# A change to a kernel

A Trainium2 kernel in raw Bass. Each change is traced through the code before it is run; then its result is given, and at the end why.

## The inputs

From the reference program:

~~~python
D_MODEL = 1024
BATCH = 1
SEQ = 256
DEPTH = 2
N_EVEN = (DEPTH + 1) // 2
N_ODD = DEPTH // 2
HEAD_DIM = 64
ATT_HEADS = D_MODEL // (2 * HEAD_DIM)
ATT_WIDTH = ATT_HEADS * HEAD_DIM
ROPE_DIM = HEAD_DIM // 4
ROPE_THETA = 500000.0
DILATED_BRANCHES = ((128, 1), (512, 4), (2048, 16))
ATT_BLOCK = 128
NEG_INF = -1e30
SSM_WIDTH = D_MODEL - ATT_WIDTH
SSM_GROUP = 16
SSM_GROUPS = SSM_WIDTH // SSM_GROUP
SSM_STATE = 64
EVEN_IN = 3 * ATT_WIDTH + SSM_WIDTH
LRU_WIDTH = D_MODEL
LRU_BLOCKS = 4
LRU_BLOCK_DIM = LRU_WIDTH // LRU_BLOCKS
CONV_WIDTH = 4
RG_C = 8.0
FFN_HIDDEN = -(-8 * D_MODEL // (3 * 256)) * 256
NORM_EPS = 1e-6
GRID_W = 64
ROPE_THETA_2 = 10000.0
Q_BLOCK = 128
EPS = 1e-6
N_MIXERS = 2
N_MEM = 256
MEM_HEADS = 4
MEM_HEAD_DIM = 128
MEM_W = MEM_HEADS * MEM_HEAD_DIM
MLA_HEADS = 8
MLA_Q_RANK = 384
MLA_KV_RANK = 256
MLA_NOPE = 128
MLA_ROPE = 64
MLA_V = 128
MLA_IN_W = MLA_Q_RANK + MLA_KV_RANK + MLA_ROPE
GQA_HEADS = 8
GQA_KV_HEADS = 2
GQA_HEAD_DIM = 128
def setup_inputs(seed=0):
    out = dict(first_inputs(seed))
    for name, value in second_inputs(seed + 1).items():
        if name != "x":
            out[name + "_2"] = value
    return out
def setup_inputs(seed=0):
    import zlib
    import numpy as np
    out = dict(_drawn_inputs(seed))
    spreads = {}
    factors = {'s5_a_re': 8.0,
     'rg_conv_b': 2.902,
     'rg_b_r': 8.0,
     'rg_b_i': 8.0,
     'mem_norm_2': 8.0,
     'norm_mix_2': 6.133,
     'memq_norm_2': 8.0,
     'memk_norm_2': 8.0,
     'mla_q_a_norm_2': 8.0,
     'mla_kv_a_norm_2': 8.0,
     'mla_q_norm_2': 8.0,
     'mla_k_norm_2': 8.0,
     'gqa_q_norm_2': 8.0,
     'gqa_k_norm_2': 8.0}
    for name, (base, spread) in spreads.items():
        noise = np.random.default_rng([zlib.crc32(name.encode()), seed]).standard_normal(out[name].shape)
        drawn = base * np.exp(spread * noise) if base else spread * noise
        out[name] = __import__('jax').numpy.asarray(drawn.astype(out[name].dtype))
    for name, factor in factors.items():
        out[name] = (out[name] * factor).astype(out[name].dtype)
    return out
~~~

## The kernel

This version passes the check below. Parts that the changes do not touch are left out, as marked.

~~~python
import numpy as np
import concourse.bass as bass
from concourse import mybir
from collections import namedtuple
from contextlib import ExitStack
F = 2816
CH = 2048
NR = 3
# ... lines 9 to 18 stand in the diff
    return ("mat", name, lead, k0, nk, tuple(cols))
def wide(name, lead, nkt):
# ... lines 21 to 23 left out
def ffn_chunks(gate, up, uo, down, lead):
    out = []
    def half(k, nk, g):
        return ("pair", gate, up, lead, k, nk, 256 * g, uo + 256 * g)
    for g in range(11):
        if g in SETS:
# ... lines 30 to 34 left out
        elif g - 1 not in SETS:
            out += [[half(0, 4, g)], [half(4, 4, g)]]
    for ci in range(11):
        k = 2 * ci
        if ci in FAST:
# ... lines 40 to 94 left out
def pack(inputs, order):
    out = np.zeros((len(order), 128, CH), np.float32)
    for n, pieces in enumerate(order):
        at = 0
        for pc in pieces:
# ... lines 100 to 103 left out
            elif pc[0] == "pair":
                _, gate, up, lead, k0, nk, cg, cu = pc
# ... lines 106 to 158 left out
    cs, sn = [], []
# ... lines 160 to 165 left out
def tables():
# ... lines 167 to 173 left out
    ident = np.eye(128, dtype=np.float32)
# ... lines 175 to 213 left out
def program(nc, A, PLAN, NCH):
    f32, f32r, i32 = mybir.dt.float32, mybir.dt.float32r, mybir.dt.int32
    ALU, ACT, AX = mybir.AluOpType, mybir.ActivationFunctionType, mybir.AxisListType
    MUL, ADD, SUB = ALU.mult, ALU.add, ALU.subtract
# ... lines 218 to 223 left out
    with top:
        S = Signals(*[top.enter_context(nc.semaphore("s_" + n)) for n in SIGNALS.split()])
# ... lines 226 to 228 left out
        X = sb("X", [128, 2, 1024])
        HTh, HTl = sb("HTh", [128, 8, 256], f32r), sb("HTl", [128, 8, 256], f32r)
        with ExitStack() as sc:
# ... lines 232 to 234 left out
            CQ_, _ = sb("CQ", [128, 16, 32]), sb("YAlgap", [128, 512])
# ... lines 236 to 248 left out
        QMT, ZA, ZB, ZC, ZD = shared(("QMT", [128, 4, 256]), *((f"Z{i}", [128, 2, 512]) for i in range(4)))
# ... lines 250 to 252 left out
        RAW = sb("RAW", [128, NR, CH])
        BC = sb("BC", [128, 1024])
        ident = sb("ident", [128, 128])
# ... lines 256 to 259 left out
        YG = sb("YG", [128, 2, 1024])
        JK = sb("JK", [128, 1024])
        PS = top.enter_context(nc.psum_tensor("PS", [128, 8, 512], f32))
# ... lines 263 to 268 left out
        def ffn_buffers(key):
            with ExitStack() as sc:
                scope.append(sc)
                TS = sb(key + "TS", [128, 4, 512])
                TH, SG = (TS[:, 2 * i:2 * i + 2, :].rearrange("p a (t c) -> p a t c", t=2) for i in range(2))
                out = [YBh, YBl, TH, SG, sb(key + "AN", [128, 2, 2, 256]), TS]
# ... lines 275 to 278 left out
        FB = [None] * 4
# ... lines 280 to 366 left out
        FFNS = ("ffn0", "ffn1", "ffn2", "ffn3")
# ... lines 368 to 371 left out
        def x_n(ed, t, half):
            return 4 * (ed - 1) + 2 * t + half + 1
# ... lines 374 to 379 left out
        def fold_n(f, g):
            return 11 * f + g + 1
        FAST_AT = [2 * a + j for a in SETS for j in (0, 1)] + [22 + ci for ci in FAST]
        FASTS = {PLAN[FFNS[f]][i]: len(FAST_AT) * f + n for f in range(4) for n, i in enumerate(FAST_AT)}
# ... lines 384 to 391 left out
        TR_ = YG[:, :, :].rearrange("p a (b c) -> p (a b) c", b=2)
        def halves(a, c, n, i):
            return a[:, c % n, :].rearrange("p (k h w) -> p k h w", k=2, h=2)[:, :, i, :]
        def set_n(f, a):
            return len(SETS) * f + SETS.index(a)
        def in_bank(g, b):
            return [h for h in range(g) if FOLD_BANK[h] == b][-1:]
# ... lines 399 to 406 left out
        def piece(c):
            return slice(512, CH) if c in FASTS else slice(0, CH)
# ... lines 409 to 420 left out
        def pe(e):
            def mm3(out, ah, al, bh, bl, start, stop, joined=False):
                e.matmul(out, ah, bh, start=start, stop=False, skip_group_check=joined)
                e.matmul(out, ah, bl, start=False, stop=False, skip_group_check=joined)
                return e.matmul(out, al, bh, start=False, stop=stop, skip_group_check=joined)
            def transp(out, src):
                p = src.shape[0]
                return e.transpose(out, src, ident[0:p, 0:p])
            def product(c, out, src, k, t, w, start, stop, joined=False):
                hi, lo = src
                ts = slice(128 * t, 128 * t + 128)
                return mm3(out, hi[:, k, ts], lo[:, k, ts], WH[:, c % NW, w], WL[:, c % NW, w], start, stop, joined)
            def four(b, src, jp, before=None):
                for j in range(2):
                    for t in range(2):
# ... lines 436 to 438 left out
                        tk = transp(PS[:, b, o:o + 128], src[:, t, 128 * (2 * jp + j):128 * (2 * jp + j) + 128])
                return tk
            def turn(ed, t, halves=(0, 1)):
                for j in halves:
                    if ed:
                        e.wait_ge(S.x, x_n(ed, t, j))
                    for i in range(4):
                        k = 4 * j + i
                        tk = transp(PS[:, 4 + 2 * t + j, 128 * i:128 * i + 128], X[:, t, 128 * k:128 * k + 128])
                    tk.then_inc(S.turn, 1)
            def edge_product(ed, c, out, t, k, w):
                ts = slice(128 * t, 128 * t + 128)
                e.wait_ge(S.hthi, htlo_n(ed, t, k))
                e.matmul(out, HTh[:, k, ts], WH[:, c % NW, w], start=k == 0, stop=False)
# ... lines 453 to 458 left out
            def first_edge():
# ... lines 460 to 484 left out
                tk.then_inc(S.used, 1)
# ... lines 486 to 502 left out
                tk.then_inc(S.used, 1)
# ... lines 504 to 525 left out
            def edge_mm(cs, per, N, banks, ed):
                edge_rows(cs, per, N, banks[0], ed)
                for k in range(8):
                    c, w = cs[k // per], slice((k % per) * N, (k % per + 1) * N)
                    tk = edge_product(ed, c, PS[:, banks[1], 0:N], 1, k, w)
                    if k % per == per - 1:
                        tk.then_inc(S.used, 1)
            def rows_mm(cs, per, nkt, N, src, banks, before=None, hook=None, off=0, keep=None, at=None):
                k = 0
                for ci, c in enumerate(cs):
                    rests_ready(e, c)
                    last = min(k + per, nkt) - 1
                    while k <= last:
# ... lines 539 to 544 left out
                        if k == last:
                            tk.then_inc(keep or S.used, 1)
# ... lines 547 to 584 left out
            def set_mm(f, a, cs, folds):
                n, m0 = set_n(f, a), 4 * FASTS[cs[0]]
                C11, C21 = BANKS[a]
# ... lines 588 to 632 left out
                add(C12, sum_of(0, 3), W(0, 3)).then_inc(S.used, 1)
                add(C12, sum_of(1, 3), W(1, 3)).then_inc(S.used, 1)
# ... lines 635 to 641 left out
                tk.then_inc(S.used, 1)
# ... lines 643 to 648 left out
                tk.then_inc(S.used, 1)
            def wide_mm(cs, ed, src_of, before, behind=None, at=0, f=None):
# ... lines 651 to 658 left out
                for ci, c in enumerate(cs[:-2]):
# ... lines 660 to 665 left out
                    for t in (1, 0) if fast and ci == 0 else (0, 1):
                        if fast and ci == t == 0:
                            e.wait_ge(S.ylo, fold_n(f, 8))
                        for k in (2 * ci, 2 * ci + 1):
                            tk = both(c, k, t)
                    tk.then_inc(S.used, 1)
                    if ci == at and behind:
                        behind()
                for t in range(2 if ed < 8 else 1):
                    for i in range(4):
# ... lines 676 to 679 left out
                        if f is not None and i == 0:
# ... lines 681 to 686 left out
                        if t == 1 and i % 2:
                            tk.then_inc(S.used, 1)
# ... lines 689 to 691 left out
            def last_rows(cs, src_of):
                n = len(cs)
                for half in range(2):
                    for i in range(4):
# ... lines 696 to 699 left out
                        if half and i % 2:
                            tk.then_inc(S.used, 1)
                    if half == 0:
                        tk.then_inc(S.fin, 1)
            def ffn(f, ed):
                cs = PLAN[FFNS[f]]
                AN = FB[f][4]
                def fold(g):
                    b = FOLD_BANK[g]
                    for h in in_bank(g, b):
                        e.wait_ge(S.ylo, fold_n(f, h))
                    for t in range(2):
                        e.wait_ge(S.an, gt_n(f, g, t))
                        for j in range(2):
                            o = j * 256 + t * 128
                            tk = transp(PS[:, b, o:o + 128], AN[:, g % 2, t, 128 * j:128 * j + 128])
                    tk.then_inc(S.fold, 1)
                def free(g, b):
                    for h in in_bank(g, b):
                        e.wait_ge(S.ylo, fold_n(f, h))
                    for h, t in [(h, BANKS[h].index(b)) for h in range(g) if b in BANKS[h]][-1:]:
                        e.wait_ge(S.an, gt_n(f, h, t))
                def group(g, folds=None):
                    for n, c in enumerate(cs[2 * g:2 * g + 2]):
                        if n and folds:
                            folds()
                        rests_ready(e, c)
                        for t, b in enumerate(BANKS[g]):
                            if n == 0:
                                free(g, b)
                            for k in range(4 * n, 4 * n + 4):
                                w = slice(512 * (k % 4), 512 * (k % 4) + 512)
                                tk = product(c, PS[:, b, :], (HTh, HTl), k, t, w, k == 0, k == 7)
                        tk.then_inc(S.used, 1)
                def two_folds(g):
                    fold(g)
# ... lines 736 to 747 stand in the diff
                e.wait_ge(S.pd, PD["AB_"])
                for ri in range(2):
                    for q in range(4):
                        tk = transp(PS[:, 6 + ri, 128 * q:128 * q + 128], AB[:, ri, 4 * q:4 * q + 4, :].rearrange("p j c -> p (j c)"))
# ... lines 752 to 793 left out
            def pairs(src, banks, ready):
                for jp in range(2):
                    four(banks[jp], src, jp, lambda j, t: ready(jp, t) if j == 0 else None).then_inc(S.uq, 1)
            def glu():
# ... lines 798 to 805 left out
                tk.then_inc(S.used, 1)
# ... lines 807 to 985 left out
            def gates(i, bks, free):
# ... lines 987 to 997 left out
            def first(fn):
# ... lines 999 to 1027 left out
            def c_turn(ks, b):
                for i, k in enumerate(ks):
                    for t in range(2):
# ... lines 1031 to 1034 left out
                        src = ZA[:, t, 128 * k:128 * k + 128] if k < 3 else ZB[:, t, 128 * (k - 3):128 * (k - 3) + 128]
# ... lines 1036 to 1148 left out
        def act(e):
# ... lines 1150 to 1152 left out
            def feed(c, ed=0):
                while n_split[0] <= min(c + NW, NCH - 1):
                    n = n_split[0]
                    e.wait_ge((S.w0, S.w1, S.w2)[n % NR], 16 * ((n - 1) // NR + 1))
                    if n >= NW:
                        e.wait_ge(S.used, n - NW + 1)
                    if n in ADDS:
                        e.activation(WL[:, n % NW, :], RAW[:, n % NR, :], ACT.Copy, scale=-1.0).then_inc(S.neg, 1)
                    if ed:
                        e.activation(WH[:, n % NW, 0:1024], RAW[:, n % NR, 0:1024], ACT.Copy).then_inc(S.hi2, 1)
                        split_hi(n, slice(1024, CH))
                    else:
                        split_hi(n, piece(n))
                    n_split[0] = n + 1
# ... lines 1167 to 1184 left out
            def row_squares(ed):
                for t in range(2):
                    if t:
                        e.wait_ge(S.rowsq, 2 * ed + 1)
                    squares(JK[:, :], X[:, t, :], 1024, st[:, 2 + t:3 + t]).then_inc(S.rowsq, 1)
# ... lines 1190 to 1206 left out
            def sums_hi(c):
                m = FASTS[c]
                e.wait_ge(S.used, c - 1)
                for q, n in enumerate(T_ORDER):
                    e.wait_ge(S.tr, 4 * m + (2, 3, 3, 4)[q])
                    copy(TSh[:, n, :], TR_[:, n, :]).then_inc(S.thi, 1)
            def wide_mm(cs, ed, behind=None, after=(), at=0, f=None):
# ... lines 1214 to 1229 left out
                def second(j):
                    if post and j == 0:
                        e.wait_ge(S.used, cs[-1] + 1)
# ... lines 1233 to 1235 left out
            def ffn(f, ed):
                cs = PLAN[FFNS[f]]
                TH = FB[f][2]
                def tanh(g):
                    p = BANKS[g]
                    e.wait_ge(S.used, cs[2 * g + (3 if g in SETS else 1)] + 1)
                    if g == 0:
                        e.wait_ge(S.rs, RSTD[f"row{ed}"])
                    for t in range(2):
                        if g > 1:
                            e.wait_ge(S.an, gt_n(f, g - 2, t))
                        e.activation(TH[:, g % 2, t, :], PS[:, p[t], 0:256], ACT.Silu, scale=st[:, 2 + t:3 + t]).then_inc(S.th, 1)
                def kept(g):
                    e.wait_ge(S.fold, fold_n(f, g))
                    copy(SR[:, g % 2, 384:512], PS[:, FOLD_BANK[g], 128:256]).then_inc(S.sa, 1)
                def fold(g, formed=False):
                    hi, lo, j = ydst(f, 2 * g)
                    if g in FAST:
                        n = FAST.index(g)
                        if not formed:
                            kept(g)
                        e.wait_ge(S.sr, 3 * (NF * f + n) + 3)
                        copy(hi[:, j:j + 2, :], pair(FOLD_BANK[g])).then_inc(S.yhi, 1)
                        copy(FB[f][6][:, n, :], SR[:, g % 2, 0:384]).then_inc(S.sfh, 1)
                        return
                    e.wait_ge(S.fold, fold_n(f, g))
                    copy(hi[:, j:j + 2, :], pair(FOLD_BANK[g])).then_inc(S.yhi, 1)
# ... lines 1263 to 1266 left out
                def group(g, *folds):
                    feed(cs[2 * g])
                    feed(cs[2 * g + 1])
                    for g_ in folds:
                        fold(g_)
                    tanh(g)
                def set_hi(a, i):
# ... lines 1274 to 1279 stand in the diff
                    m0 = 4 * FASTS[cs[2 * a]]
                    e.wait_ge(S.tr, m0 + 5 + 2 * i + j)
                    e.wait_ge(S.qt, 4 * set_n(f, a) + 1 + i + 2 * j)
                    copy(set_t(f, a, i, j)[0], TR_[:, 2 * i + j, :]).then_inc(S.thi, 1)
                def half_of(c, i):
                    n = c + NW
                    if i == 0:
                        assert n_split[0] == n
                        e.wait_ge((S.w0, S.w1, S.w2)[n % NR], 16 * ((n - 1) // NR + 1))
# ... lines 1289 to 1295 stand in the diff
                    e.wait_ge(S.qa, n + 1)
                    if a > SETS[0]:
                        e.wait_ge(S.an, gt_n(f, [g for g in range(a) if C22 in BANKS[g]][-1], 1))
                    copy(PS[:, C22, :], PS[:, C11, :]).then_inc(S.cu, 1)
                    e.wait_ge(S.qt, 4 * n + 2)
                    copy(FB[f][5][:, 3, :], PS[:, C12, :]).then_inc(S.c7, 1)
# ... lines 1302 to 1325 stand in the diff
                def two_folds(g):
                    fold(g)
                    fold(g + 1)
                edge_mm(cs[0:2], ed)
# ... lines 1330 to 1351 stand in the diff
            def head_squares(name, zs, nh, d):
                n0 = HSQ[name]
# ... lines 1354 to 1359 left out
            def all_squares(out, src, d):
                e.activation(out, src, ACT.Square, scale=d ** -0.5).then_inc(S.hsq, 1)
# ... lines 1362 to 1411 left out
            e.wait_ge(S.w1, 16)
            e.activation(WH[:, 1, 0:1024], RAW[:, 1, 0:1024], ACT.Copy).then_inc(S.hi1, 1)
# ... lines 1414 to 1509 left out
            def attention0():
                for h in range(10):
# ... lines 1512 to 1519 left out
                    if 0 <= h - 1 < 8:
                        dst, src = PT0[:, (h - 1) % 2, :, :].rearrange("p t k -> p (t k)"), PS[:, 2 + (h - 1) % 2, :]
# ... lines 1522 to 1783 left out
            e.wait_ge(S.x, x_n(8, 0, 1))
            e.dma_start(A["out"][0:128, 512:1024], X[:, 0, 512:1024]).then_inc(S.c_o1, 16)
            e.wait_ge(S.x, x_n(8, 1, 1) + 1)
            e.dma_start(A["out"][128:256, 768:1024], X[:, 1, 768:1024]).then_inc(S.c_o1, 16)
            e.wait_ge(S.c_o1, 32)
        def dve(e):
# ... lines 1790 to 1792 left out
            def split_lo(c, w=slice(0, CH)):
                e.tensor_tensor(WL[:, c % NW, w], RAW[:, c % NR, w], WH[:, c % NW, w].bitcast(f32), SUB).then_inc(S.lo, 1)
            def feed(c, ed=0):
                while n_split[0] <= min(c + NW, NCH - 1):
                    n = n_split[0]
                    n_split[0] = n + 1
                    if n in ADDS:
                        continue
                    if ed:
                        e.wait_ge(S.hi2, ed)
                        e.tensor_tensor(WL[:, n % NW, 0:1024], RAW[:, n % NR, 0:1024], WH[:, n % NW, 0:1024].bitcast(f32), SUB)
                    e.wait_ge(S.hi, n + 4)
                    split_lo(n, slice(1024, CH) if ed else piece(n))
            def rest(out, src, hi, gain=None):
                if gain is None:
                    return e.tensor_tensor(out, src, hi.bitcast(f32), SUB)
                return e.scalar_tensor_tensor(out, src, gain, hi.bitcast(f32), MUL, SUB)
# ... lines 1810 to 1823 left out
            def add(ed, t):
                for hf in range(2):
                    x = X[:, t, 512 * hf:512 * hf + 512]
# ... lines 1827 to 1832 left out
            def post_add(ed, t):
                e.wait_ge(S.rs, RSTD[f"p{ed}{t}"])
                for hf in range(2):
                    x = X[:, t, 512 * hf:512 * hf + 512]
# ... lines 1837 to 1842 left out
            def rows_mm(cs, hook=None):
                for ci, c in enumerate(cs):
# ... lines 1845 to 1860 stand in the diff
                    e.wait_ge(S.thi, 4 * m + q + 1)
                    rest(TSl[:, n, :], TR_[:, n, :], TSh[:, n, :]).then_inc(S.tlo, 1)
# ... lines 1863 to 1882 left out
            def combine_second(f, c):
# ... lines 1884 to 1889 left out
                e.wait_ge(S.used, c + 1)
                join(PS[:, 2, :], 2, Q, 5)
            def wide_mm(cs, ed, behind=None, after=(), at=0, f=None):
# ... lines 1893 to 1900 stand in the diff
                        combine_second(f, c)
# ... lines 1902 to 1909 stand in the diff
                        after[ci]()
# ... lines 1911 to 1920 left out
                if ed < 8:
                    feed(cs[-2], ed)
                    turn(ed, 0)
                    e.wait_ge(S.used, cs[-1] + 1)
# ... lines 1925 to 1927 left out
                e.tensor_tensor(X[:, 1, 0:512], PS[:, 2, :], X[:, 1, 0:512], ADD).then_inc(S.x, 1)
                e.wait_ge(S.used, cs[-1] + 1)
                for q in range(2):
                    x = X[:, 1, 512 + 256 * q:768 + 256 * q]
                    e.tensor_tensor(x, PS[:, 3, 256 * q:256 * q + 256], x, ADD).then_inc(S.x, 1)
            def ffn(f, ed, after=()):
                cs = PLAN[FFNS[f]]
                TH, AN = FB[f][2], FB[f][4]
                def gate(g):
                    p = BANKS[g]
                    for t in range(2):
                        e.wait_ge(S.th, gt_n(f, g, t))
                        if g > 1 and t == 0:
                            e.wait_ge(S.fold, fold_n(f, g - 2))
                        e.scalar_tensor_tensor(AN[:, g % 2, t, :], PS[:, p[t], 256:512], st[:, 2 + t:3 + t], TH[:, g % 2, t, :],
                                               MUL, MUL).then_inc(S.an, 1)
                def form_sums(g):
                    n, P, R = NF * f + FAST.index(g), PS[:, FOLD_BANK[g], :], SR[:, g % 2, :]
                    e.wait_ge(S.sa, n + 1)
                    if FAST.index(g):
                        e.wait_ge(S.ylo, fold_n(f, g - 2))
                    e.tensor_tensor(R[:, 128:256], P[:, 0:128], R[:, 384:512], SUB).then_inc(S.sr, 1)
                    e.tensor_tensor(P[:, 128:256], P[:, 384:512], R[:, 384:512], ADD).then_inc(S.sf, 1)
                    e.wait_ge(S.sr, 3 * n + 1)
                    e.wait_ge(S.sf, 2 * n + 1)
                    e.tensor_tensor(R[:, 384:512], P[:, 384:512], R[:, 384:512], ADD).then_inc(S.sf, 1)
                    e.wait_ge(S.sf, 2 * n + 2)
                    e.tensor_tensor(R[:, 0:128], R[:, 384:512], P[:, 0:128], SUB).then_inc(S.sr, 1)
                    e.wait_ge(S.sr, 3 * n + 2)
                    e.tensor_tensor(R[:, 256:384], P[:, 256:384], R[:, 0:128], SUB).then_inc(S.sr, 1)
                def fold(g, formed=False):
                    hi, lo, j = ydst(f, 2 * g)
                    if g in FAST:
                        n = NF * f + FAST.index(g)
                        if not formed:
                            form_sums(g)
                        e.wait_ge(S.yhi, fold_n(f, g))
                        rest(lo[:, j:j + 2, :], pair(FOLD_BANK[g]), hi[:, j:j + 2, :])
                        e.wait_ge(S.sfh, n + 1)
                        rest(FB[f][7][:, n % NF, :], SR[:, g % 2, 0:384], FB[f][6][:, n % NF, :]).then_inc(S.ylo, 1)
                        return
                    e.wait_ge(S.yhi, fold_n(f, g))
                    rest(lo[:, j:j + 2, :], pair(FOLD_BANK[g]), hi[:, j:j + 2, :]).then_inc(S.ylo, 1)
                def forms():
                    R = SR[:, 0, :].rearrange("p (a b) -> p a b", a=2)
                    out = JK[:, 512:1024], FB[f][5][:, 2, :]
                    for i, k in enumerate((0, 2)):
# ... lines 1975 to 1981 left out
                        e.tensor_tensor(Q[:, 2, :], R[:, 0, 0:128], R[:, 0, 128:256], SUB).then_inc(S.gs, 1)
                        e.wait_ge(S.gs, n + 1)
                        e.tensor_tensor(Q[:, 1, :], Q[:, 0, :], R[:, 0, 0:128], SUB).then_inc(S.gs, 1)
                        e.wait_ge(S.gs, n + 3)
                        e.tensor_tensor(Q[:, 3, :], R[:, 1, 0:128], Q[:, 1, :], SUB).then_inc(S.gs, 1)
# ... lines 1987 to 1991 left out
                def group(g, *folds):
                    feed(cs[2 * g])
                    feed(cs[2 * g + 1])
# ... lines 1995 to 2021 stand in the diff
                        e.wait_ge(S.hi, n + 4)
                    else:
                        assert n_split[0] == n
                        e.wait_ge(S.n1h, early[0] + 1)
# ... lines 2026 to 2059 stand in the diff
                    gate(a + 1)
                    feed(cs[2 * a + 3])
                def two_folds(g):
                    fold(g)
                    fold(g + 1)
                turn(ed, 1)
                feed(cs[0] - 1)
                e.wait_ge(S.rowsq, 2 * ed + 2)
                e.wait_ge(S.htlo, htlo_n(ed, 1, 7))
                forms()
                feed(cs[0])
                e.wait_ge(S.rs, RSTD[f"row{ed}"])
# ... lines 2072 to 2111 stand in the diff
                    e.wait_ge(S.mhi, 4 * i + j + 1)
                    for k in (2 * j, 2 * j + 1):
# ... lines 2114 to 2122 left out
            def head_sum(name, sq, d):
                n = 1024 // d
                e.wait_ge(S.hsq, HSQ[name] + 1)
                e.tensor_reduce(st[:, SO[name]:SO[name] + n], sq.rearrange("p a (h d) -> p (a h) d", d=d), AX.X, ADD).then_inc(S.hsum, 1)
            def reduce_2pi(x, n):
# ... lines 2128 to 2130 left out
                e.tensor_scalar(n, n, MAGIC, None, SUB).then_inc(S.pd, pd.up())
# ... lines 2132 to 2157 left out
            def factor():
# ... lines 2159 to 2169 left out
                e.tensor_tensor(FI, N1, N2, SUB).then_inc(S.pd, pd.up())
# ... lines 2171 to 2184 left out
            e.tensor_tensor(WL[:, 1, 0:1024], RAW[:, 1, 0:1024], WH[:, 1, 0:1024].bitcast(f32), SUB).then_inc(S.lo1, 1)
# ... lines 2186 to 2193 left out
            def late_b():
# ... lines 2195 to 2199 left out
                e.tensor_tensor(AB[:, 0, :, :], AB[:, 0, :, :], CT_[:, 1, :, :], SUB).then_inc(S.pd, pd.up())
# ... lines 2201 to 2609 left out
            def memory_squares(z):
# ... lines 2611 to 2615 left out
                e.tensor_reduce(st[:, SO["g3"]:SO["g3"] + 8], sq.rearrange("p a (h d) -> p (a h) d", d=128), AX.X, ADD).then_inc(S.hsum, 1)
# ... lines 2617 to 2626 left out
            ffn(3, 7)
        def pool(e):
# ... lines 2629 to 2647 left out
            def gain_row(i, ed):
                e.wait_ge(S.x, x_n(ed, 1, 1))
                e.dma_start(BC[:, :], A["rows"][:, 1024 * i:1024 * i + 1024]).then_inc(S.c_bc, 16)
# ... lines 2651 to 2656 stand in the diff
            e.memset(hp[:, 1:2], MAGIC).then_inc(S.fills, 1)
            e.memset(RT[:, :, 0:1], 0.0).then_inc(S.rtz, 1)
# ... lines 2659 to 2667 left out
            e.tensor_scalar(angn[:, :, :], angn[:, :, :], MAGIC, None, SUB).then_inc(S.pg, 1)
# ... lines 2669 to 2686 left out
            e.tensor_tensor(CFe[:, 1, :, :], CFe[:, 1, :, :], CQ_[:, :, :], SUB).then_inc(S.pp, 1)
            ropes = Tally()
            e.wait_ge(S.pa, PA["rope"])
            for n, Z in enumerate((Qn, Kn)):
# ... lines 2691 to 2694 left out
                for t in range(2):
# ... lines 2696 to 2706 left out
                    e.tensor_tensor(zv[:, :, 0:8], RA[:, :, 0:8], RB[:, :, 8:16], SUB).then_inc(S.ropes, ropes.up())
# ... lines 2708 to 2714 left out
            e.dma_start(BC[:, :], A["rows"][:, 0:1024]).then_inc(S.c_bc, 16)
            post_rsqrt(1, 0)
# ... lines 2717 to 2722 stand in the diff
            mem_rows()
            row_rsqrt(2)
            mem_rsqrt(0)
            head_rsqrt("memk0", 8)
            post_rsqrt(3, 0)
# ... lines 2728 to 2733 stand in the diff
            e.memset(KPT[:, :, :], 0.0).then_inc(S.fills, 1)
            e.dma_start(tb[:, :, :, :], A["tab2"][:, 0:256].rearrange("p (c t d) -> p c t d", c=2, t=2)).then_inc(S.c_tb, 16)
# ... lines 2736 to 2746 left out
            head_rsqrt("memk1", 8)
# ... lines 2748 to 2753 stand in the diff
            row_rsqrt(6)
            head_rsqrt("g0", 8)
            head_rsqrt("g2", 4)
# ... lines 2757 to 2762 stand in the diff
                    e.wait_ge(S.hi, c + 1)
                elif c >= NR:
                    e.wait_ge(S.lo, lo_n(c - NR))
                if c - NR in FASTS:
                    m = FASTS[c - NR]
                    e.wait_ge(S.tr, 4 * m + (4 if m % len(FAST_AT) >= NS or m % 2 else 6))
                e.dma_start(RAW[:, c % NR, :], A["w"][c]).then_inc((S.w0, S.w1, S.w2)[c % NR], 16)
            e.dma_start(X[:, 0, :], A["x"][0:128, :]).then_inc(S.c_x0, 16)
            e.dma_start(ident[:, :], A["tab"][:, 0:128]).then_inc(S.c_id, 16)
            e.dma_start(RAW[:, 0, 0:512], A["w"][0, :, 0:512]).then_inc(S.w0a, 16)
            e.dma_start(RAW[:, 0, 512:1024], A["w"][0, :, 512:1024]).then_inc(S.w0b, 16)
            e.dma_start(RAW[:, 0, 1024:1536], A["w"][0, :, 1024:1536]).then_inc(S.w0c, 16)
            e.dma_start(RAW[:, 0, 1536:2048], A["w"][0, :, 1536:2048]).then_inc(S.w0d, 16)
            e.dma_start(X[:, 1, :], A["x"][128:256, :]).then_inc(S.c_x1, 16)
# ... lines 2777 to 2787 left out
            for t in range(2):
                e.wait_ge(S.x, x_n(8, t, 0))
                e.dma_start(A["out"][128 * t:128 * t + 128, 0:512], X[:, t, 0:512]).then_inc(S.c_o0, 16)
            e.wait_ge(S.x, x_n(8, 1, 1))
            e.dma_start(A["out"][128:256, 512:768], X[:, 1, 512:768]).then_inc(S.c_o0, 16)
# ... lines 2793 to 2813 left out
    PLAN, order = plan()
# ... lines 2815 to 2834 left out
~~~

## The check

Each version is built for the chip and then run in the instruction-level simulator with its race detector on. The run must end, and the outputs must be finite and agree with the reference within bounds. A version can fail by a data race, a semaphore race, a deadlock, NaN or inf, wrong values, a read of memory that it has not written, or a refusal by the build. The simulator fills memory that was never written with NaN and refuses most reads of bytes that still belong to an earlier tile. The race detector takes semaphore waits and drains, with what follows from them, as order. Queue order serves between TensorE's matmuls and transposes, except in the row-tile case below; on another engine it does not order a compute instruction's write after an earlier compute instruction's read, whatever the distance. It also counts as data races, when nothing orders them, two engines on one PSUM bank and 32-partition quadrant, reads included; two matmuls from different row tiles of one tiling mode into one bank and quadrant; and two Pool instructions in which different Q7 cores both read or both write the same 16 partitions, the cores being counted from each operand's start partition. A wait on an engine's compute instruction covers its earlier compute instructions. Most reads of SBUF or PSUM bytes last written under another tensor's name are refused, padding included.

## Change 1, to the kernel above

~~~diff
--- before.py
+++ after.py
@@ -9,10 +9,10 @@
 NW = 3
 FAST = (2, 4, 6, 8)
 NF = len(FAST)
-SETS = (3, 6, 9)
+SETS = (2, 5, 7, 9)
 NS = 2 * len(SETS)
-BANKS = ((0, 1), (6, 7), (4, 5), (0, 2), (1, 3), (6, 7), (2, 4), (3, 5), (0, 1), (6, 4), (7, 5))
-FOLD_BANK = (0, 6, 7, 0, 1, 6, 2, 3, 0, 6, 4)
+BANKS = ((0, 1), (2, 3), (4, 5), (6, 7), (1, 3), (4, 6), (5, 7), (0, 1), (2, 3), (4, 6), (5, 7))
+FOLD_BANK = (0, 2, 0, 2, 1, 4, 5, 3, 0, 6, 4)
 EV_OUT = (0, 2, 4, 6)
 OUT0 = (0, 2, 8, 10, 4, 6)
 def cut(name, lead, k0, nk, cols):
@@ -736,12 +736,11 @@
                     fold(g + 1)
                 edge_mm(cs[0:2], 4, 512, BANKS[0], ed)
                 group(1)
-                group(2, lambda: two_folds(0))
-                set_mm(f, 3, cs[6:10], lambda: fold(2))
-                group(5, lambda: two_folds(3))
-                set_mm(f, 6, cs[12:16], lambda: fold(5))
-                group(8, lambda: two_folds(6))
-                set_mm(f, 9, cs[18:22], lambda: fold(8))
+                set_mm(f, 2, cs[4:8], lambda: two_folds(0))
+                group(4, lambda: two_folds(2))
+                set_mm(f, 5, cs[10:14], lambda: fold(4))
+                set_mm(f, 7, cs[14:18], lambda: two_folds(5))
+                set_mm(f, 9, cs[18:22], lambda: two_folds(7))
                 e.wait_ge(S.ylo, fold_n(f, 7))
                 wide_mm(cs[22:], ed + 1, lambda k: ydst(f, k), lambda ci: e.wait_ge(S.ylo, fold_n(f, 9 if ci == FAST[0] else ci)), lambda: two_folds(9), 0, f)
             def b_turn():
@@ -1274,6 +1273,8 @@
                     m0 = 4 * FASTS[cs[2 * a]]
                     e.wait_ge(S.used, cs[2 * a - 2 + i])
                     for j in range(2):
+                        if j and i == 0 and a - 2 in SETS:
+                            e.wait_ge(S.used, cs[2 * a - 2] + 1)
                         e.wait_ge(S.tr, m0 + 2 * i + j + 1)
                         copy(set_t(f, a, i, j)[0], TR_[:, 2 * i + j, :]).then_inc(S.thi, 1)
                 def late_hi(a, i, j):
@@ -1289,7 +1290,7 @@
                         e.wait_ge(S.used, c + 1)
                     copy(halves(WH, n, NW, i), halves(RAW, n, NR, i)).then_inc(S.hi if i else S.n1h, 1)
                     n_split[0] = n + i
-                def column_set(a, *folds):
+                def column_set(a, gates, folds):
                     n = set_n(f, a)
                     C11, C12, C22 = BANKS[a][0], *BANKS[a + 1]
                     half_of(cs[2 * a - 1], 0)
@@ -1302,24 +1303,33 @@
                     late_hi(a, 0, 0)
                     late_hi(a, 1, 0)
                     half_of(cs[2 * a - 1], 1)
-                    tanh(a - 1)
+                    for g in gates:
+                        tanh(g)
                     e.wait_ge(S.qc, n + 1)
                     copy(PS[:, C12, :], PS[:, C22, :]).then_inc(S.cv, 1)
                     late_hi(a, 0, 1)
                     late_hi(a, 1, 1)
-                    if folds[0] in FAST:
-                        kept(folds[0])
+                    if a + 2 in SETS:
                         feed(cs[2 * a])
-                        fold(folds[0], True)
-                        fold(folds[1])
+                        feed(cs[2 * a + 1])
+                        set_hi(a + 2, 0)
                         feed(cs[2 * a + 2])
-                        fold(folds[2])
-                    else:
+                        for g in folds:
+                            fold(g)
+                        set_hi(a + 2, 1)
+                        return
+                    if a == SETS[-1]:
+                        feed(cs[2 * a])
                         fold(folds[0])
                         feed(cs[2 * a + 1])
-                        for g in folds[1:]:
+                        feed(cs[2 * a + 2])
+                        fold(folds[1])
+                    else:
+                        feed(cs[2 * a])
+                        feed(cs[2 * a + 1])
+                        for g in folds:
                             fold(g)
-                    feed(cs[2 * a + 2])
+                        feed(cs[2 * a + 2])
                     tanh(a)
                     tanh(a + 1)
                     feed(cs[2 * a + 3])
@@ -1330,22 +1340,18 @@
                 tanh(0)
                 forms()
                 feed(cs[1])
+                set_hi(2, 0)
                 feed(cs[2])
-                tanh(1)
-                feed(cs[3])
-                fold(0)
-                set_hi(3, 0)
-                feed(cs[4])
-                set_hi(3, 1)
-                column_set(3, 1, 2)
-                set_hi(6, 0)
-                feed(cs[10])
-                set_hi(6, 1)
-                column_set(6, 3, 4, 5)
-                set_hi(9, 0)
-                feed(cs[16])
-                set_hi(9, 1)
-                column_set(9, 6, 7, 8)
+                set_hi(2, 1)
+                column_set(2, (1,), (0, 1))
+                set_hi(5, 0)
+                feed(cs[8])
+                fold(2)
+                fold(3)
+                set_hi(5, 1)
+                column_set(5, (4,), (4,))
+                column_set(7, (5, 6), (5, 6))
+                column_set(9, (7, 8), (7, 8))
                 if f < 3:
                     e.activation(st[:, 60:62], mh[:, 0:2], ACT.Exp)
                 wide_mm(cs[22:], ed + 1, lambda: two_folds(9), at=0, f=f)
@@ -1845,16 +1851,6 @@
                     feed(c)
                     if hook:
                         hook(ci)
-            def sums(c):
-                m = FASTS[c]
-                B12, B11, B21, B22 = (RAW[:, c % NR, 512 * n:512 * n + 512] for n in range(4))
-                e.wait_ge(S.tlo, 4 * m)
-                e.tensor_tensor(TR_[:, 2, :], B22, B12, SUB).then_inc(S.tr, 1)
-                e.wait_ge(S.tr, 4 * m + 1)
-                e.tensor_tensor(TR_[:, 1, :], TR_[:, 2, :], B11, ADD).then_inc(S.tr, 1)
-                e.tensor_tensor(TR_[:, 0, :], B12, B11, SUB).then_inc(S.tr, 1)
-                e.wait_ge(S.tr, 4 * m + 2)
-                e.tensor_tensor(TR_[:, 3, :], B21, TR_[:, 1, :], SUB).then_inc(S.tr, 1)
             def sums_lo(c):
                 m = FASTS[c]
                 for q, n in enumerate(T_ORDER):
@@ -1893,8 +1889,6 @@
                 for ci, c in enumerate(cs[:-2]):
                     if ci == at and behind:
                         behind()
-                    if f is not None and ci == 0:
-                        sums(cs[FAST[0]])
                     if f is not None and ci + 1 == FAST[-1]:
                         combine_first(f)
                     if f is not None and ci == FAST[-1]:
@@ -1902,8 +1896,6 @@
                     if f is not None and ci == 0:
                         sums_lo(cs[FAST[0]])
                     feed(c)
-                    if f is not None and ci and ci + 3 in FAST:
-                        sums(cs[ci + 3])
                     if f is not None and ci and ci + 2 in FAST:
                         sums_lo(cs[ci + 2])
                     if ci < len(after):
@@ -1995,27 +1987,10 @@
                     for g_ in folds:
                         fold(g_)
                     gate(g)
-                def set_raw(a, i):
-                    c, m0 = cs[2 * a + i], 4 * FASTS[cs[2 * a]]
-                    B12, B11, B21, B22 = (RAW[:, c % NR, 512 * n:512 * n + 512] for n in range(4))
-                    if m0 and i == 0:
-                        e.wait_ge(S.tlo, m0)
-                    e.wait_ge((S.w0, S.w1, S.w2)[c % NR], 16 * ((c - 1) // NR + 1))
-                    e.tensor_tensor(TR_[:, 2 * i, :], B22, B12, SUB).then_inc(S.tr, 1)
-                    e.wait_ge(S.tr, m0 + 2 * i + 1)
-                    e.tensor_tensor(TR_[:, 2 * i + 1, :], TR_[:, 2 * i, :], B11, ADD).then_inc(S.tr, 1)
                 def set_rest(a, n, i, j):
                     e.wait_ge(S.thi, 4 * FASTS[cs[2 * a]] + n)
                     hi, lo = set_t(f, a, i, j)
                     rest(lo, TR_[:, 2 * i + j, :], hi).then_inc(S.tlo, 1)
-                def late_raw(a, i, j):
-                    c, m0 = cs[2 * a + i], 4 * FASTS[cs[2 * a]]
-                    B12, B11, B21, B22 = (RAW[:, c % NR, 512 * n:512 * n + 512] for n in range(4))
-                    e.wait_ge(S.tlo, m0 + 2 * i + j + 1)
-                    if j == 0:
-                        e.tensor_tensor(TR_[:, 2 * i, :], B12, B11, SUB).then_inc(S.tr, 1)
-                    else:
-                        e.tensor_tensor(TR_[:, 2 * i + 1, :], B21, TR_[:, 2 * i + 1, :], SUB).then_inc(S.tr, 1)
                 def half_rest(c, i):
                     n = c + NW
                     if i:
@@ -2026,34 +2001,42 @@
                         early[0] += 1
                     rest(halves(WL, n, NW, i), halves(RAW, n, NR, i), halves(WH, n, NW, i)).then_inc(S.lo if i else S.n1l, 1)
                     n_split[0] = n + i
-                def column_set(a, *folds):
+                def column_set(a, gates, folds):
                     n = set_n(f, a)
                     C21, C22, M7 = BANKS[a][1], BANKS[a + 1][1], FB[f][5][:, 3, :]
-                    late_raw(a, 1, 0)
                     half_rest(cs[2 * a - 1], 0)
                     set_rest(a, 5, 0, 0)
                     e.wait_ge(S.c7, n + 1)
                     e.wait_ge(S.qt, 4 * n + 4)
                     e.tensor_tensor(PS[:, C21, :], PS[:, C22, :], M7, ADD).then_inc(S.j1, 1)
                     set_rest(a, 6, 1, 0)
-                    late_raw(a, 1, 1)
                     half_rest(cs[2 * a - 1], 1)
-                    gate(a - 1)
+                    for g in gates:
+                        gate(g)
                     e.wait_ge(S.cv, n + 1)
                     e.tensor_tensor(PS[:, C22, :], PS[:, C22, :], M7, ADD).then_inc(S.j2, 1)
                     set_rest(a, 7, 0, 1)
                     set_rest(a, 8, 1, 1)
-                    if folds[0] in FAST:
-                        form_sums(folds[0])
+                    if a + 2 in SETS:
                         feed(cs[2 * a])
-                        fold(folds[0], True)
-                        fold(folds[1])
                         feed(cs[2 * a + 1])
-                        fold(folds[2])
-                    else:
+                        set_rest(a + 2, 1, 0, 0)
+                        set_rest(a + 2, 2, 0, 1)
+                        feed(cs[2 * a + 2])
+                        for g in folds:
+                            fold(g)
+                        set_rest(a + 2, 3, 1, 0)
+                        set_rest(a + 2, 4, 1, 1)
+                        return
+                    if a == SETS[-1]:
+                        feed(cs[2 * a])
                         fold(folds[0])
                         feed(cs[2 * a + 1])
-                        for g in folds[1:]:
+                        fold(folds[1])
+                    else:
+                        feed(cs[2 * a])
+                        feed(cs[2 * a + 1])
+                        for g in folds:
                             fold(g)
                     feed(cs[2 * a + 2])
                     gate(a)
@@ -2072,40 +2055,22 @@
                 gate(0)
                 feed(cs[1])
                 forms_lo()
+                set_rest(2, 1, 0, 0)
+                set_rest(2, 2, 0, 1)
                 feed(cs[2])
-                gate(1)
-                feed(cs[3])
-                set_raw(3, 0)
-                set_rest(3, 1, 0, 0)
-                set_rest(3, 2, 0, 1)
-                set_raw(3, 1)
-                fold(0)
-                feed(cs[4])
-                set_rest(3, 3, 1, 0)
-                set_rest(3, 4, 1, 1)
-                late_raw(3, 0, 0)
-                late_raw(3, 0, 1)
-                column_set(3, 1, 2)
-                set_raw(6, 0)
-                set_rest(6, 1, 0, 0)
-                set_rest(6, 2, 0, 1)
-                set_raw(6, 1)
-                feed(cs[10])
-                set_rest(6, 3, 1, 0)
-                set_rest(6, 4, 1, 1)
-                late_raw(6, 0, 0)
-                late_raw(6, 0, 1)
-                column_set(6, 3, 4, 5)
-                set_raw(9, 0)
-                set_rest(9, 1, 0, 0)
-                set_rest(9, 2, 0, 1)
-                set_raw(9, 1)
-                feed(cs[16])
-                set_rest(9, 3, 1, 0)
-                set_rest(9, 4, 1, 1)
-                late_raw(9, 0, 0)
-                late_raw(9, 0, 1)
-                column_set(9, 6, 7, 8)
+                set_rest(2, 3, 1, 0)
+                set_rest(2, 4, 1, 1)
+                column_set(2, (1,), (0, 1))
+                set_rest(5, 1, 0, 0)
+                set_rest(5, 2, 0, 1)
+                feed(cs[8])
+                fold(2)
+                fold(3)
+                set_rest(5, 3, 1, 0)
+                set_rest(5, 4, 1, 1)
+                column_set(5, (4,), (4,))
+                column_set(7, (5, 6), (5, 6))
+                column_set(9, (7, 8), (7, 8))
                 wide_mm(cs[22:], ed + 1, lambda: two_folds(9), after, 0, f)
             def mem_lo(i):
                 for j in range(4):
@@ -2651,6 +2616,49 @@
             def mem_rows():
                 for t in range(2):
                     e.dma_start(MN[:, t, :], A["mem"][128 * t:128 * t + 128, :]).then_inc(S.c_mem, 16)
+            def sums(c):
+                m = FASTS[c]
+                B12, B11, B21, B22 = (RAW[:, c % NR, 512 * n:512 * n + 512] for n in range(4))
+                e.wait_ge(S.tlo, 4 * m)
+                e.wait_ge((S.w0, S.w1, S.w2)[c % NR], 16 * ((c - 1) // NR + 1))
+                e.tensor_tensor(TR_[:, 2, :], B22, B12, SUB).then_inc(S.tr, 1)
+                e.wait_ge(S.tr, 4 * m + 1)
+                e.tensor_tensor(TR_[:, 1, :], TR_[:, 2, :], B11, ADD).then_inc(S.tr, 1)
+                e.tensor_tensor(TR_[:, 0, :], B12, B11, SUB).then_inc(S.tr, 1)
+                e.wait_ge(S.tr, 4 * m + 2)
+                e.tensor_tensor(TR_[:, 3, :], B21, TR_[:, 1, :], SUB).then_inc(S.tr, 1)
+            def ffn(f, ed):
+                cs = PLAN[FFNS[f]]
+                def set_raw(a, i):
+                    c, m0 = cs[2 * a + i], 4 * FASTS[cs[2 * a]]
+                    B12, B11, B21, B22 = (RAW[:, c % NR, 512 * n:512 * n + 512] for n in range(4))
+                    if i == 0:
+                        if m0:
+                            e.wait_ge(S.tlo, m0)
+                        if a == SETS[0]:
+                            e.wait_ge(S.x, x_n(ed, 1, 1))
+                    e.wait_ge((S.w0, S.w1, S.w2)[c % NR], 16 * ((c - 1) // NR + 1))
+                    e.tensor_tensor(TR_[:, 2 * i, :], B22, B12, SUB).then_inc(S.tr, 1)
+                    e.wait_ge(S.tr, m0 + 2 * i + 1)
+                    e.tensor_tensor(TR_[:, 2 * i + 1, :], TR_[:, 2 * i, :], B11, ADD).then_inc(S.tr, 1)
+                def late_raw(a, i, j):
+                    c, m0 = cs[2 * a + i], 4 * FASTS[cs[2 * a]]
+                    B12, B11, B21, B22 = (RAW[:, c % NR, 512 * n:512 * n + 512] for n in range(4))
+                    e.wait_ge(S.tlo, m0 + 2 * i + j + 1)
+                    if j == 0:
+                        e.wait_ge(S.tr, m0 + 2 * i + 2)
+                        e.tensor_tensor(TR_[:, 2 * i, :], B12, B11, SUB).then_inc(S.tr, 1)
+                    else:
+                        e.tensor_tensor(TR_[:, 2 * i + 1, :], B21, TR_[:, 2 * i + 1, :], SUB).then_inc(S.tr, 1)
+                for a in SETS:
+                    set_raw(a, 0)
+                    set_raw(a, 1)
+                    late_raw(a, 0, 0)
+                    late_raw(a, 0, 1)
+                    late_raw(a, 1, 0)
+                    late_raw(a, 1, 1)
+                for ci in FAST:
+                    sums(cs[22 + ci])
             e.memset(mh[:, :], -0.5).then_inc(S.fills, 1)
             e.wait_ge(S.fills, 1)
             e.memset(hp[:, 0:1], TWO_PI / 4).then_inc(S.fills, 1)
@@ -2717,6 +2725,7 @@
             post_rsqrt(1, 1)
             gain_row(2, 1)
             row_rsqrt(1)
+            ffn(0, 1)
             post_rsqrt(2, 0)
             post_rsqrt(2, 1)
             gain_row(1, 2)
@@ -2728,6 +2737,7 @@
             post_rsqrt(3, 1)
             gain_row(3, 3)
             row_rsqrt(3)
+            ffn(1, 3)
             post_rsqrt(4, 0)
             post_rsqrt(4, 1)
             e.wait_ge(S.x, x_n(4, 1, 1))
@@ -2748,6 +2758,7 @@
             head_rsqrt("n1", 8)
             head_rsqrt("nk1", 8)
             row_rsqrt(5)
+            ffn(2, 5)
             e.wait_ge(S.x, x_n(6, 1, 1))
             e.dma_start(tbg[:, :, :, :], A["tab2"][:, 256:768].rearrange("p (c t d) -> p c t d", c=2, t=2)).then_inc(S.c_tb, 16)
             e.dma_start(GRg[:, :, :], A["rows"][:, 4224:4480].rearrange("p (a d) -> p a d", a=2)).then_inc(S.c_gr, 16)
@@ -2757,6 +2768,7 @@
             head_rsqrt("g1", 8)
             head_rsqrt("g3", 8)
             row_rsqrt(7)
+            ffn(3, 7)
         def sync(e):
             def weights(c):
                 if c - NR in ADDS:
~~~

### Trace

1. The hunks, in order.
- Constants: `SETS` becomes (2, 5, 7, 9), `NS` = 8, `len(FAST_AT)` = 12; new `BANKS` and `FOLD_BANK`.
- PE `ffn`: four `set_mm` calls and `group(4)`, with folds moved.
- ACT `set_hi`: one extra `S.used` wait. ACT `column_set`: takes `gates` and `folds`, with three branches. ACT `ffn`: new call order.
- DVE: `sums`, `set_raw` and `late_raw` removed; `column_set` and `ffn` mirror ACT.
- Pool: `sums`, `set_raw` and `late_raw` added (`TR_`, `RAW`, `S.tr`, `S.tlo`, `S.w0..2`, `S.x`); four `ffn` calls.

2. Legality. The Pool operands are `RAW` and `TR_` (a view of `YG`), both fp32 SBUF over 128 partitions from partition 0. No PSUM operand appears, and each Q7 core keeps its own 16 partitions. `S.tr` now has Pool as its only incrementer. The size of the `set_t` buffers is left out.

3. `S.tr` counts, f=0, a=2, m0=0. `set_raw` gives 1, 2 (slots 0, 1) and 3, 4 (slots 2, 3). `late_raw` gives 5 (slot 0), 6 (slot 1), 7 (slot 2), 8 (slot 3), matching `late_hi`'s `m0 + 5 + 2 * i + j`. Eight per set equals 4 per `FASTS` entry; a=5, 7, 9 have m0 = 8, 16, 24, and `sums` starts at m=8, base 32.
- `late_raw(a, 0, 0)` overwrites slot 0, read by Pool's op 2: closed by the new `e.wait_ge(S.tr, m0 + 2 * i + 2)`. The DVE read is covered by `S.tlo >= m0 + 1`, and the ACT read by `S.thi` behind it.
- `late_raw(a, 0, 1)` waits `S.tlo >= m0 + 2`, which follows `S.tr >= m0 + 2`.
- `set_raw(a, 0)` waits `S.tlo >= m0`, the eighth rest of the previous set, which follows all eight ops.

4. Pool `sums`. Does op 3 overwrite slot 0 under a reader? Slot 0's earlier readers lie behind `S.tlo >= 4 * m`. Op 2 and op 3 touch disjoint slots. Op 4 rewrites nothing that op 2 read, and reads slot 1 after `S.tr >= 4 * m + 2`. The new weight wait covers `RAW`.

5. `RAW` reuse. Sync waits `4 * m + (4 if m % len(FAST_AT) >= NS or m % 2 else 6)`. For m=0 that is 6, the last read of chunk `cs[4]`; for m=1 it is 8; for m=8 it is 36. All agree with step 3.

6. Bank reuse on PE through `free` and `in_bank`. Group 4 uses banks 1 and 3: last users are group 0 (t=1) and group 1 (t=1), waited on `S.an`. `fold(7)` lands in bank 3, last held by group 4 and then by `BANKS[8]` = (2, 3). PE runs `set_mm(f, 7, ...)` writing banks 0, 1, 2, 3, then `set_mm(f, 9, ..., lambda: two_folds(7))`. `fold(7)` transposes into `PS[:, 3, ...]` after waiting only `S.ylo` for `in_bank(7, 3)`, which is empty, and `S.an >= gt_n(f, 7, t)`.

7. Who else touches bank 3 then? It is C22 of set 7 and group 8's t=1 bank. DVE `gate(8)` reads `PS[:, 3, 256:512]` at t=1, and ACT `tanh(8)` reads `PS[:, 3, 0:256]`. In `column_set(9, (7, 8), (7, 8))` the gates run as 7 then 8. `fold(7)` waits only for gate 7, so within `fold` nothing orders its write after `tanh(8)` or `gate(8)`.

8. Is the gap closed before `folds()` is called? That call sits inside `set_mm`, in lines that are left out. In DVE's `column_set(9)` the gates are followed by a wait on `S.cv` and the `S.j2` add, then `set_rest(9, 7)` and `set_rest(9, 8)`. In ACT the `S.cv` copy follows `tanh(8)`. PE must consume `S.j2` or `S.tlo >= m0 + 7` for the last products of the set; either, if waited before `folds()`, covers `gate(8)`, since a wait on a DVE instruction covers its earlier ones. The position of `folds()` cannot be fixed from the printed lines.

9. The same pattern in the other folds, old against new. Old: fold 2 went to bank 7 (group 1, gated earlier), fold 5 to bank 6 (its own), fold 8 to bank 0 (its own), so `fold`'s own `S.an` wait sufficed for ordering. New: fold 0 to bank 0, t=0 of its own group; fold 1 to bank 2, own; fold 2 to bank 0, behind `in_bank` = [0]; fold 3 to bank 2, behind [1]; fold 4 to bank 1, own; fold 5 to bank 4, own; fold 6 to bank 5, own; fold 8 to bank 0, group 7's bank, gated before gate 8. Fold 7 alone writes a bank of a later group. The Trainium skill, PSUM — Partial Sum Buffer, states that two engines on one bank and quadrant collide even at disjoint columns.

10. `TH` and `AN` slots. `tanh(7)` waits `S.an` of group 5; `gate(7)` waits `S.fold >= fold_n(f, 5)`. PE folds 5 and 6 inside `set_mm(7)`, and gate 7 runs in `column_set(9)`, after them. `gate(5)` needs fold 3, done in `group(4)`. `gate(4)` needs fold 2, done in `group(4)`. No cycle arises here.

11. A cycle over `RAW` with NR=3? Pool `set_raw(2, 0)` needs chunk `cs[4]`, whose load needs `lo_n(cs[1])`. DVE `feed(c)` splits up to `c + 3`, so `cs[1]` was split before the FFN. `feed(cs[1])` splits `cs[4]`, `feed(cs[2])` splits `cs[5]`. `cs[7]` loads after `S.tr >= 6`, needing `S.tlo >= 2`, issued before `feed(cs[2])`. For a=5 to 7: `feed(cs[11])` splits `cs[14]`, whose load follows `cs[11]` release at `S.tr >= m0 + 8`, which needs `S.tlo >= m0 + 4` only. `set_raw(7, 0)` waits `S.tlo >= 16`, given earlier in `column_set(5)`. The chain advances.

12. `sums` timing. The first waits `S.tlo >= 32` and chunk `cs[24]`, loaded after `cs[21]` is split by `feed(cs[18])`, present in both engines' last-set branches. The old order ran `sums` after `two_folds(9)`; Pool needs no fold. `post_rsqrt` follows `ffn` on Pool, and its results are needed only once the t=0 half of the wide product is done; `row_rsqrt(ed)` precedes `ffn`.

13. `YG` aliasing. `set_raw` at `SETS[0]` waits `S.x >= x_n(ed, 1, 1)`, closing earlier `post_add` use of `YG`. Other users are left out.

14. `set_hi(a + 2, 0)` overwrites `set_t` buffers read by the previous set; the added `S.used >= cs[2 * a - 2] + 1` wait addresses j=1, i=0. For i=1 the wait is `cs[2 * a - 1]`, the same count, so j=1 there is covered only up to chunk `cs[2 * a - 2]`; the buffer mapping of `set_t` is left out.

15. Weighing. The counts, Pool hazards and `RAW` chain close on printed lines. The open item is `fold(7)` into bank 3 against `tanh(8)` and `gate(8)`: `fold` itself does not order it. Both consumers place their folds after the `S.cv`, `S.j2` and final `set_rest` lines, which suggests PE folds late in the set, after the `S.j2` add that follows `gate(8)`. No printed line proves a fault. The forecast is a pass; the riskiest access is that transpose, closed by `gate(8)` preceding the `S.j2` increment if PE waits on it first, with a data race the likeliest alternative.

Verdict before the run: it passes the check (chance of passing: 52 in 100).

### Result

The version failed with a data race.

~~~text
PsumBankConflict: PSUM bank conflict (core 0): PE WRITE(PS) and the earlier Activation READ(PS) both use PSUM bank 6, partitions 0-31, and nothing orders them: the earlier instruction is Activation instruction #280 and engine PE is only synchronized with Activation instructions through #279.
Prior Instruction I-1740 : ACT Activation wait:S[s_an]>=16 out=[dt.float32@ffn0TS_set+768:[[2048, 128], [1, 256]]] in=[dt.float32@PS_set+3072:[[4096, 128], [1, 256]], 0, dt.float32@st_set+3:[[64, 128], [1, 1]], 0] func=ActivationFunctionType.Silu  update:S[s_th]++1
Current Instruction I-7828 :  PE Matmult wait:S[s_an]>=19 out=[dt.float32@PS_set+3072:[[4096, 128], [1, 128]]] in=[dt.float32@ident_set:[[128, 128], [1, 128]], dt.float32@ffn0AN_set+512:[[1024, 128], [1, 128]]] start_tensor_calc=True stop_tensor_calc=True is_transpose=True tile_size=(128, 128) tile_position=(0, 0) 
~~~

## Trying a fix

The write is `fold(9)`: bank 6 is `FOLD_BANK[9]`, and `AN` offset 512 is slot 1, t=0. PE's wait, `S.an` 19, likely is gate 9 at t=0. The earlier read is `tanh(9)` at t=1: `st` column 3, `TH` offset 768, and `S.an` 16 for gate 7. The change made `BANKS[9]` (4, 6) but kept fold 9 in bank 6, so t=0's gate no longer covers the bank's readers; t=1's does. The fold can enter its group's t=0 bank instead. Swapping the two fold banks would put fold 10 in bank 6, while the wide product's printed wait at `FAST[0]` is for fold 9. `BANKS[9]` = (6, 4) avoids that. Every other fold enters its own t=0 bank or another group's; fold 7, in group 8's t=1 bank, precedes this report and drew none.

~~~diff
--- before.py
+++ after.py
@@ -12,5 +12,5 @@
 SETS = (2, 5, 7, 9)
 NS = 2 * len(SETS)
-BANKS = ((0, 1), (2, 3), (4, 5), (6, 7), (1, 3), (4, 6), (5, 7), (0, 1), (2, 3), (4, 6), (5, 7))
+BANKS = ((0, 1), (2, 3), (4, 5), (6, 7), (1, 3), (4, 6), (5, 7), (0, 1), (2, 3), (6, 4), (5, 7))
 FOLD_BANK = (0, 2, 0, 2, 1, 4, 5, 3, 0, 6, 4)
 EV_OUT = (0, 2, 4, 6)
~~~

Fold 9 now enters the bank whose readers its first `S.an` wait covers, and fold 10 enters bank 4 after gate 10, which follows both gates of group 9. C12 and C22 of set 9 stay 5 and 7, so the ACT copy still enters a bank that holds no fold. C21 becomes bank 4, last used by fold 5, as C21 of set 7 is fold 4's bank. The left-out `set_mm` waits and a later fault in the wide product remain the risk; a pass is somewhat likelier. Chance of passing: 62 in 100.

The patched version gave wrong values.

~~~text
output 0 (1, 256, 1024): relative error 1.119e+00 (under 2e-2 is asked for); farthest at (0, 216, 619): 36.57469177246094 for -19.22854232788086
~~~

### A second try, on top of the first

The bank conflict is gone, and wrong values it hid now show. The change's bank tables likely caused them. In a set, ACT copies C11 into C22 and DVE writes C21. PE likely adds to both without a start, which adds only where the written-bits are set. A transpose here, fp32 and with a start, clears its bank's bits and sets only its own 128 columns. Set 2 had C21 and C22 in banks 5 and 7, which `turn` had just transposed. Set 7 had C21 in bank 1, after fold 4. The first try put set 9's C21 in bank 4, after fold 5. The old tables kept C21 and C22 off such banks: 2 and 3, then 4 and 5. The new tables give 2 and 3, 5 and 7, 1 and 3, 5 and 7, each last filled by full products.

~~~diff
--- before.py
+++ after.py
@@ -12,6 +12,6 @@
 SETS = (2, 5, 7, 9)
 NS = 2 * len(SETS)
-BANKS = ((0, 1), (2, 3), (4, 5), (6, 7), (1, 3), (4, 6), (5, 7), (0, 1), (2, 3), (6, 4), (5, 7))
-FOLD_BANK = (0, 2, 0, 2, 1, 4, 5, 3, 0, 6, 4)
+BANKS = ((0, 1), (6, 7), (4, 2), (5, 3), (1, 3), (4, 5), (6, 7), (0, 1), (2, 3), (6, 5), (4, 7))
+FOLD_BANK = (0, 6, 0, 2, 0, 4, 6, 3, 0, 6, 4)
 EV_OUT = (0, 2, 4, 6)
 OUT0 = (0, 2, 8, 10, 4, 6)
~~~

Transposes now leave their residue only in banks that a later C11 or C12 starts afresh. Each fold that enters its own group's bank takes the t=0 one, and folds 9 and 10 keep banks 6 and 4. Group 4 now waits for gate 3 in bank 3, and fold 4 waits for fold 2 in bank 0; both complete earlier on DVE. The left-out waits of `set_mm`, and a bank assumed there or in the wide product, remain the risk. A pass is likelier than not. Chance of passing: 70 in 100.

The patched version passed the check.

The pass confirms both tables together, in simulation only; the patched version was not run on a chip. No run isolates the written-bits reading, which guesses at left-out `set_mm` lines. What last fills banks 2 and 3 before set 2 stands in left-out lines too, so "each last filled by full products" is unproved there. The sets and Pool work stay. "Only in banks that a later C11 or C12 starts afresh" is false: after `turn`, group 1 starts banks 6 and 7. `fold(7)` still enters group 8's t=1 bank.

## Why change 1 failed

The rule, stated by the message and by the Trainium skill, PSUM — Partial Sum Buffer: two engines may not touch one bank and quadrant unordered. `fold` waits for its own group's t=0 gate before its first transposes, so that wait alone makes an own bank safe only if it serves t=0. Before the change `BANKS[9]` = (6, 4) made it so.

The wrong values have a likely second rule, from the same page: a matmul without `first_mm` adds only where the written-bit is set, ScalarE and VectorE writes set no bit, and a starting write clears the bits of the whole bank in the quadrants that it writes. Whether PE adds to C21 and C22 in that way stands in left-out lines. If it does, both banks need the bits set on every column added to, which a full product after the last transpose ensures; the earlier tables likely gave them one.

A chip is exposed to the first fault too (not run): the transposes overwrite columns 0:128 and 256:384, which the t=1 Silu and `gate(9)` at t=1 read, and the skill page reports a collision error with wrong reads.

The trace in hindsight. Step 9 went wrong. It ran the folds from 0 to 8, skipped 9 and 10, and closed with "Fold 7 alone writes a bank of a later group". Read as a bank that already holds a later group's products, that is true but tests too little; read as any bank that a later group uses, it is false, since fold 2's bank 0 also serves group 7. It wrote "own" for folds 1, 4, 5 and 6 and treated an own bank as safe without asking which t the bank serves; those four are t=0 banks. No step visited `two_folds(9)`'s banks.

Setting `FOLD_BANK[9]` = 6 beside `BANKS[9]` = (4, 6) shows the t=1 bank. PE's printed `S.ylo` waits for folds 7 and 8 do not help: those folds come before `tanh(a)` and `gate(a)` in `column_set`. Step 15's "The open item is `fold(7)` into bank 3" was therefore false: `fold(9)` was open too, though parts of PE's `wide_mm` are left out, so the printed lines alone do not prove the race.

The suspicion of steps 6 to 8, `fold(7)` into bank 3, was not reported; the patched version keeps `FOLD_BANK[7]` = 3 and `BANKS[8]` = (2, 3), likely ordered inside `set_mm`.

No step asked what written-bits `turn` and the folds leave in the banks of C21 and C22. The printed tables show that set 2 had them in 5 and 7, straight after `turn`; what that does to the sums rests on left-out lines.

To carry over. When a change rewrites PSUM bank tables, run every index to the last, unchanged entries included, and check that the wait before the first write into the bank covers each last reader of that bank, per half t. Then check what written-bits the bank's last PE write leaves for any product that adds without a start.
